# A change to a kernel

A Trainium2 kernel in Tile for eight cores. Each change is traced through the code before it is run; then its result is given, and at the end why.

## The inputs

From the reference program:

~~~python
D_MODEL = 1024
BATCH = 1
SEQ = 1024
DEPTH = 1
N_BRANCH = 4
MIX = D_MODEL // 4
ML_HEADS = 4
ML_DH = MIX // ML_HEADS
ML_CHUNK = 64
GLA_HEADS = 4
GLA_DH = MIX // GLA_HEADS
GLA_RANK = 16
GLA_TAU = 16.0
GLA_CHUNK = 16
CONF_WIDTH = 31
SC_WIDTH = 3
FFN_WIDTH = 3
FFN_HIDDEN = ((8 * D_MODEL // 3 + 255) // 256) * 256
EPS = 1e-6
IN_SPLITS = (
    ("ml_q", MIX), ("ml_k", MIX), ("ml_v", MIX), ("ml_o", MIX),
    ("ml_i", ML_HEADS), ("ml_f", ML_HEADS),
    ("gla_q", MIX), ("gla_k", MIX), ("gla_v", MIX), ("gla_r", MIX), ("gla_a", GLA_RANK),
    ("conf", 2 * MIX),
    ("sc", 3 * MIX),
    ("gate", N_BRANCH * D_MODEL),
)
IN_WIDTH = sum(w for _, w in IN_SPLITS)
kernel_name = "hybrid_gated_mlstm_gla_conformer_shortconv_block"
_drawn_inputs = setup_float32
def setup_float32(seed: int = 0) -> dict:
    key = jax.random.key(0)
    keys = list(jax.random.split(key, 40))
    def nrm(shape, scale):
        return jax.random.normal(keys.pop(), shape, jnp.float32) * scale
    L = DEPTH
    D = D_MODEL
    return {
        "x": nrm((BATCH, SEQ, D), 1.0),
        "c": nrm((BATCH, D), 1.0),
        "ada_w": nrm((L, D, 6 * D), 0.5 * D ** -0.5),
        "ada_b": nrm((L, 6 * D), 0.02),
        "tm_pre_g": 1.0 + nrm((L, D), 0.05),
        "tm_post_g": 1.0 + nrm((L, D), 0.05),
        "cm_pre_g": 1.0 + nrm((L, D), 0.05),
        "cm_post_g": 1.0 + nrm((L, D), 0.05),
        "w_in": nrm((L, D, IN_WIDTH), D ** -0.5),
        "ml_i_bias": nrm((L, ML_HEADS), 0.1),
        "ml_f_bias": 3.0 + nrm((L, ML_HEADS), 0.5),
        "ml_norm_g": 1.0 + nrm((L, MIX), 0.05),
        "w_ml_out": nrm((L, MIX, D), MIX ** -0.5),
        "gla_w_a2": nrm((L, GLA_RANK, MIX), GLA_RANK ** -0.5),
        "gla_a_bias": nrm((L, MIX), 0.1),
        "gla_norm_g": 1.0 + nrm((L, MIX), 0.05),
        "w_gla_out": nrm((L, MIX, D), MIX ** -0.5),
        "conf_dw_w": nrm((L, CONF_WIDTH, MIX), CONF_WIDTH ** -0.5),
        "conf_dw_b": nrm((L, MIX), 0.02),
        "conf_ln_g": 1.0 + nrm((L, MIX), 0.05),
        "conf_ln_b": nrm((L, MIX), 0.02),
        "w_conf_out": nrm((L, MIX, D), MIX ** -0.5),
        "conf_out_b": nrm((L, D), 0.02),
        "sc_dw_w": nrm((L, SC_WIDTH, MIX), SC_WIDTH ** -0.5),
        "w_sc_out": nrm((L, MIX, D), MIX ** -0.5),
        "merge_gate_b": nrm((L, N_BRANCH * D), 0.02),
        "w_o": nrm((L, D, D), D ** -0.5),
        "ffn_w_up": nrm((L, D, 2 * FFN_HIDDEN), D ** -0.5),
        "ffn_dw_w": nrm((L, FFN_WIDTH, 2 * FFN_HIDDEN), FFN_WIDTH ** -0.5),
        "ffn_w_down": nrm((L, FFN_HIDDEN, D), FFN_HIDDEN ** -0.5),
    }
def setup_float32(seed=0):
    import zlib
    import numpy as np
    out = dict(_drawn_inputs(seed))
    spreads = {}
    factors = {'tm_post_g': 3.828,
     'cm_pre_g': 2.903,
     'cm_post_g': 3.894,
     'ml_i_bias': 64.0,
     'ml_norm_g': 8.0,
     'gla_a_bias': 8.0,
     'gla_norm_g': 8.0,
     'conf_dw_b': 8.0,
     'conf_ln_g': 8.0,
     'conf_ln_b': 40.845,
     'conf_out_b': 29.215,
     'merge_gate_b': 8.0}
    for name, (base, spread) in spreads.items():
        noise = np.random.default_rng([zlib.crc32(name.encode()), seed]).standard_normal(out[name].shape)
        drawn = base * np.exp(spread * noise) if base else spread * noise
        out[name] = __import__('jax').numpy.asarray(drawn.astype(out[name].dtype))
    for name, factor in factors.items():
        out[name] = (out[name] * factor).astype(out[name].dtype)
    return out
def setup_inputs():
    return {k: jnp.asarray(v).astype(jnp.bfloat16) for k, v in setup_float32(0).items()}
~~~

## The kernel

This version passes the check below. Parts that the changes do not touch are left out, as marked.

~~~python
import numpy as np
import ml_dtypes
import concourse.bass as bass
import concourse.tile as tile
from concourse import mybir
from concourse import replica_groups as rgm
from concourse.libnrt import PhysicalAddress
BF = mybir.dt.bfloat16
F = mybir.dt.float32
I16 = mybir.dt.int16
A = mybir.ActivationFunctionType
O = mybir.AluOpType
X = mybir.AxisListType.X
ds = bass.ds
G8 = [list(range(8))]
EPS = 1e-6
NEG = -1e30
HW = 352
def input_shard_spec():
    return {
        "c": (None, ("core_a", "core_b", "hbm")),
        "ada_w": (None, ("core_a", "core_b", "hbm"), None),
    }
# ... lines 24 to 44 left out
def kernel(tc, ins, outs):
    nc = tc.nc
    V, S, P, T = nc.vector, nc.scalar, nc.gpsimd, nc.tensor
# ... lines 48 to 54 left out
    with tc.sbuf_pool(name="sb", bufs=1) as sb, tc.sbuf_pool(name="rot", bufs=2) as rot, \
            tc.psum_pool(name="ps", bufs=1) as ps:
        def psum(shape, dt, tag, bufs, name):
            return ps.tile(shape, dt, tag=tag, bufs=bufs, name=name)
        def mm(shape, name, dt=F):
            return psum(shape, dt, "mm", 4, name)
        def sm(shape, name, dt=F):
            return psum(shape, dt, "sm", 4, name)
        def t_(shape, dt, name, **k):
            return sb.tile(shape, dt, name=name, **k)
        live = []
        cap_now = [3.3]
        def ld(out, in_, cost=0.0, q=None, cap=None):
            cap = cap or cap_now[0]
            d = (q or nc.sync).dma_start(out=out, in_=in_)
            if cost:
                tot = 0.0
                for prev, c_ in reversed(live):
                    tot += c_
                    if tot >= cap:
                        tc.add_manual_dep(d.ins, prev.ins.name,
# ... lines 76 to 80 left out
        def v128(name):
            return ins[name][0, :].rearrange("(r c) -> r c", c=128)
# ... lines 83 to 88 left out
        xh = [t_([128, 4, 1024], BF, f"x_sb{h}", tag=f"bigA{h}") for h in range(2)]
# ... lines 90 to 106 left out
        cob = t_([128, 1024], BF, "cob")
        x_own = t_([128, 1024], BF, "x_own")
        ada_r = t_([128, 4096], BF, "ada_r", tag="w_up_s")
        ident, ones, negm = cb[:, 0, :], cb[:, 1, :], cb[:, 2, :]
        ndexp, ones4, d4 = cf[:, 0:512], cf[:, 512:640], cf[:, 640:644]
        oneh, ngm, nj0 = co[:, 0:8], co[:, 8:16], co[:, 16:24]
        def load_x(q):
            for tt in (2 * q, 2 * q + 1):
                ld(xh[tt // 4][:, tt % 4, :], x_d[:, tt, :], 0.8)
        def load_w1(j):
            ld(w1[j][:], w_in[:, :, ds(offs[j], 128)], 1.5)
        def load_wg(b):
            for k in (0, 4):
                ld(wg[b][:, k:k + 4], w_in[:, k:k + 4, ds(pid * 128 + 3352 + 1024 * b, 128)], 0.75)
# ... lines 121 to 126 left out
        def row(r0, n, src):
            ld(R3[r0:r0 + n, :], src)
# ... lines 129 to 159 left out
        epsh = t_([128, 8], F, "epsh")
        epsc = t_([128, 1], F, "epsc")
        cbias = t_([128, 2], F, "cbias")
        nz = t_([4, 128], F, "nz")
# ... lines 164 to 167 left out
        pay = t_([128, 140], F, "pay")
        sA = t_([128, 8, 128], BF, "sA")
        sB = t_([128, 8, 128], BF, "sB")
        sC = t_([128, 8, 160], BF, "sC")
        rA = t_([128, 8, 128], BF, "rA")
        rB = t_([128, 8, 128], BF, "rB")
        rC = t_([128, 8, 160], BF, "rC")
        V.memset(warm_in[:], 0.0)
        V.memset(R2[:], 0.0)
        V.memset(cob[:], 0.0)
        V.memset(on1[:], 1.0)
        V.memset(epsh[:], -0.5)
        V.memset(epsc[:], EPS)
        V.memset(cbias[:, 0:1], EPS)
        V.memset(cbias[:, 1:2], float(np.log(0.5)))
# ... lines 183 to 188 left out
        V.memset(pay[:, 139:140], 0.0)
        V.memset(sC[:, 0, 0:32], 0.0)
        keep = tc.keep_in_program_order
        keep(S.preload_act_table_set("natural_log_exp_and_others"))
        def a2a(dst, src, pat="R p S f -> S p R f"):
            with tc.collective(replica_groups=G8, shared_outs=[dst], sems=1) as cc:
                inc = cc.remote_dma_broadcast_einops(dst, src, remote_sem=cc.sems[0], rearrange=pat)
                cc.wait_inc(cc.sems[0], inc, acquire=[dst])
        def ag(dst, src):
            with tc.collective(replica_groups=G8, shared_outs=[dst], sems=1) as cc:
                inc = cc.remote_dma_broadcast_einops(dst, src, remote_sem=cc.sems[0], repeat="R p f -> S p R f")
                cc.wait_inc(cc.sems[0], inc, acquire=[dst])
        ET = mybir.EngineType
        with tc.manual_schedule(engines={ET.PE, ET.Activation, ET.DVE, ET.Pool}):
            ce = t_([128, 4], F, "ce")
            S.activation(ce[:, 0:1], c_sb[:], A.Exp, scale=-1.0)
            V.tensor_scalar(out=ce[:, 1:2], in0=ce[:, 0:1], scalar1=1.0, scalar2=None, op0=O.add)
            V.reciprocal(ce[:, 2:3], ce[:, 1:2])
            cs = t_([128, 1], BF, "cs")
            V.tensor_tensor(out=cs[:], in0=ce[:, 2:3], in1=c_sb[:], op=O.mult)
            def mod_mm(w, n, name):
                pm = sm([128, 32], "pm" + name)
                for i in range(n):
                    T.matmul(pm[:, i:i + 1], w[:, 128 * i:128 * i + 128], cs[:], start=True, stop=True)
                mine = t_([128, n], F, "mm" + name)
                V.tensor_copy(mine[:], pm[:, 0:n])
                ev = t_([128, 8, n], F, "me" + name)
                res = t_([128, n], F, "mr" + name)
                def fin(bias):
                    V.tensor_reduce(out=res[:], in_=ev[:].rearrange("p r i -> p i r"), axis=X, op=O.add)
                    V.tensor_tensor(out=res[:], in0=res[:], in1=bias, op=O.add)
                return res, ev, mine, fin
            mod_t, ev_t, mine_t, fin_t = mod_mm(ada_t, 16, "t")
            ag(ev_t[:], mine_t[:])
            wbg = t_([128, 8, 256], BF, "wbg", tag="ada_t")
            ld(wbg[:], w_in[:, :, 2584:2840], 1.6)
            def to_cols(R, n, name):
                v = t_([128, n], F, name)
                pv = sm([128, n], "pv", BF)
                T.transpose(pv[:], R[0:n, :], ident[0:n, 0:n])
                V.tensor_copy(v[:], pv[:])
                return v
            v0 = to_cols(R0, 56, "v0")
            G1 = t_([128, 8], F, "G1")
            SH1 = mod_t[:, 0:8]
            ssq = t_([128, 8], F, "ssq")
            lnx = t_([128, 8], F, "lnx")
            rs = t_([128, 8], F, "rs")
            hTf = t_([128, 8, 1024], BF, "hT", tag="bigB0")
            hTh = [hTf[:, 4 * i:4 * i + 4, :] for i in range(2)]
            def sq_a(tt):
                jk = rot.tile([128, 1024], BF, name="jk", tag="jk")
                S.activation(jk[:], xh[tt // 4][:, tt % 4, :], A.Square, accum_out=ssq[:, tt:tt + 1])
            def sq_v(tt):
                jv = rot.tile([128, 1024], BF, name="jv", tag="jk")
                V.scalar_tensor_tensor(out=jv[:], in0=xh[tt // 4][:, tt % 4, :], scalar=1.0, in1=xh[tt // 4][:, tt % 4, :],
                                       op0=O.mult, op1=O.mult, accum_out=ssq[:, tt:tt + 1])
            def rstd_x(q):
                sl = slice(2 * q, 2 * q + 2)
                S.activation(lnx[:, sl], ssq[:, sl], A.Ln, scale=1.0 / 1024, bias=epsc[:])
                S.activation(rs[:, sl], lnx[:, sl], A.Exp, scale=-0.5)
            def x_scale(q):
                h = q // 2
                for tt in (2 * q, 2 * q + 1):
                    V.tensor_scalar(out=xh[h][:, tt % 4, :], in0=xh[h][:, tt % 4, :], scalar1=rs[:, tt:tt + 1], scalar2=None, op0=O.mult)
            def x_tr(h):
                px = []
                for kp in range(4):
                    p_ = (mm if h == 0 else sm)([128, 2, 512], "px", BF)
                    if h == 1 and kp == 0:
                        for _ in range(44):
                            T.transpose(p_[:, 0, 0:128], warm_in[:, 0:128], ident)
                    for k2 in range(2):
                        kt = 2 * kp + k2
                        for tt in range(4):
                            T.transpose(p_[:, k2, 128 * tt:128 * tt + 128], xh[h][:, tt, 128 * kt:128 * kt + 128], ident)
                        px.append(p_[:, k2, :])
                return px
            def ev_x(h, px, kt, on_act=False):
                o = hTh[kt // 4][:, kt % 4, 512 * h:512 * h + 512]
                if on_act:
                    S.activation(o, px[kt], A.Identity, scale=G1[:, kt:kt + 1], bias=SH1[:, kt:kt + 1])
                else:
                    V.tensor_scalar(out=o, in0=px[kt], scalar1=G1[:, kt:kt + 1], scalar2=SH1[:, kt:kt + 1],
                                    op0=O.mult, op1=O.add)
            def warm(n):
                pw = mm([128, 512], "warm")
                for i in range(n):
                    T.matmul(pw[:], ident, warm_in[:], start=True, stop=True)
            warm(8)
            sq_a(0)
            sq_v(1)
            rstd_x(0)
            sq_a(2)
            sq_v(3)
            rstd_x(1)
            x_scale(0)
            x_scale(1)
            sq_v(5)
            pvw = sm([128, 68], "pvw", BF)
            T.transpose(pvw[:], R1[:], ident[0:68, 0:68])
            cw = t_([128, 68], BF, "cw")
            V.tensor_copy(cw[:, 0:6], pvw[:, 0:6])
            V.tensor_scalar(out=cw[:, 6:68], in0=pvw[:, 6:68], scalar1=0.5, scalar2=None, op0=O.mult)
            fin_t(v0[:, 8:24])
            V.scalar_tensor_tensor(out=G1[:], in0=mod_t[:, 8:16], scalar=1.0, in1=v0[:, 0:8], op0=O.add, op1=O.mult)
            px0 = x_tr(0)
            sq_a(4)
            sq_a(6)
            rstd_x(2)
            sq_a(7)
            rstd_x(3)
            x_scale(2)
            ev_x(0, px0, 0)
            x_scale(3)
            px1 = x_tr(1)
            for kt in range(1, 8):
                ev_x(0, px0, kt, kt in (2, 3, 6, 7))
            for kt in range(8):
                ev_x(1, px1, kt, kt in (2, 3, 6, 7))
            hTo = t_([128, 8, 128], BF, "hTo")
            V.tensor_copy(hTo[:, 0:4], hTh[0][:, :, ds(pid * 128, 128)])
            S.activation(hTo[:, 4:8], hTh[1][:, :, ds(pid * 128, 128)], A.Copy)
            hv = t_([128, 16], F, "hv")
            dg = t_([128, 68, 128], BF, "dg", tag="bigD")
            def diag(eng, i0):
                eng.tensor_tensor(out=dg[:, i0:i0 + 4, :], in0=ident.unsqueeze(1).to_broadcast([128, 4, 128]),
                                  in1=cw[:, i0:i0 + 4].unsqueeze(2).to_broadcast([128, 4, 128]), op=O.mult)
            for i0 in range(0, 32, 4):
                diag(P, i0)
            cap_now[0] = 1.5
            load_wg(1)
            load_wg(0)
            ld(cob[0:1, :], ins["conf_out_b"][:, :])
            for q in range(4):
                ld(ada_r[:, 1024 * q:1024 * q + 1024], ada_d[:, 2048 + 1024 * q:3072 + 1024 * q], 0.8)
            wouts = []
            xa = [t_([128, 4, 1024], BF, f"w_b{h}", tag=f"bigA{h}") for h in range(2)]
            for i, nm in enumerate(("w_sc_out", "w_conf_out", "w_gla_out", "w_ml_out")):
                w = xa[i // 2][:, 2 * (i % 2):2 * (i % 2) + 2, :]
                for k in range(2):
                    ld(w[:, k], ins[nm][0, 128 * k:128 * k + 128, :], 0.8)
                wouts.append(w)
            w_sc, w_conf, w_gla, w_ml = wouts
            w_o = t_([128, 8, 1024], BF, "w_o_s")
            for k in range(8):
                ld(w_o[:, k], ins["w_o"][0, 128 * k:128 * k + 128, :], 0.8)
# ... lines 336 to 340 left out
            w_dn = []
            def load_dn(j, tag):
                r0, r1 = ((0, 128), (128, 256), (256, 352))[j]
                w = t_([128, 8, 1024], BF, f"w_dn{j}", tag=tag)
                for s4 in range(8):
                    ld(w[0:r1 - r0, s4], dn_d[r0:r1, s4, :], 0.8)
                w_dn.append(w)
            def proj(w, h, name, k0=0, k1=8, p_=None):
                p_ = p_ or mm([128, 512], name)
                for kt in range(k0, k1):
                    T.matmul(p_[:], w[:, kt, :], hTh[kt // 4][:, kt % 4, 512 * h:512 * h + 512], start=kt == 0, stop=kt == 7)
                return p_
            def toks(p_):
                return p_[:].rearrange("p (s t) -> p s t", s=4)
            gs = [t_([128, 8, 128], BF, f"gs{i}") for i in range(4)]
            gr = [t_([128, 8, 128], BF, f"gr{i}") for i in range(4)]
            def gate(b, h):
                return proj(wg[b], h, "p2")
            def gate_fin(b, h, p2):
                S.activation(gs[b][:, 4 * h:4 * h + 4, :], toks(p2), A.Tanh, scale=0.5, bias=hv[:, b:b + 1])
            def a2a_many(pairs):
                with tc.collective(replica_groups=G8, shared_outs=[d[:] for d, _, _ in pairs], sems=len(pairs)) as cc:
                    incs = []
                    for i, (d, s_, kind) in enumerate(pairs):
                        kw = {"rearrange": "R p S f -> S p R f"} if kind else {"repeat": "R p f -> S p R f"}
                        incs.append(cc.remote_dma_broadcast_einops(d[:], s_[:], remote_sem=cc.sems[i], **kw))
                    for i, (d, _, _) in enumerate(pairs):
                        cc.wait_inc(cc.sems[i], incs[i], acquire=[d[:]])
# ... lines 369 to 440 left out
            def decay(i):
                n = 32 * (i + 1)
                V.tensor_tensor(out=D3[:, :, o3[i]:o3[i] + n], in0=bg[:, :, n - 1:n].to_broadcast([128, 2, n]), in1=bg[:, :, 0:n], op=O.subtract)
# ... lines 444 to 450 left out
            PW = t_([128, 4, 128], BF, "PW")
# ... lines 452 to 581 left out
            GM = t_([128, 10, 8], F, "GM")
# ... lines 583 to 591 left out
            L = t_([128, 6, 8], F, "Lw")
# ... lines 593 to 611 left out
            def prods(eng, c0, n, w_, j0, j1):
                nj = j1 - j0
                eng.tensor_tensor(out=prod[:, j0:j1, c0:c0 + 2 * n].rearrange("p j (a e) -> p j a e", a=2),
                                  in0=stb[:, j0:j1, c0:c0 + 2 * n].rearrange("p j (a e) -> p j a e", a=2),
                                  in1=w_[:, :, j0:j1].rearrange("p a j -> p j a").unsqueeze(3).to_broadcast([128, nj, 2, n]), op=O.mult)
# ... lines 617 to 629 left out
            def conv(i):
                for k in range(31):
                    T.matmul(pc[:, i, :], dg[:, 6 + 2 * k + i, :], cu[:, i, 2 + k:130 + k], start=k == 0, stop=k == 30)
# ... lines 633 to 652 left out
            tsl = [slice(0, 64), slice(64, 128)]
            def branch(b, w, u):
                pys = []
                for hh in range(2):
                    py = mm([128, 4, 128], "py")
                    for k4 in range(4):
                        kt = 4 * hh + k4
                        for i in range(2):
                            T.matmul(py[:, k4, :], w[:, i, 128 * kt:128 * kt + 128], u[:, i, :], start=i == 0,
                                     stop=(i == 1 and b != 2))
                        if b == 2:
                            T.matmul(py[:, k4, :], cob[:, 128 * kt:128 * kt + 128], ones, start=False, stop=True)
                    pys.append(py)
                return pys
            def gated(b, pys, hh, t=slice(0, 128)):
                hs = slice(4 * hh, 4 * hh + 4)
                V.scalar_tensor_tensor(out=mg[b][:, hs, t], in0=gr[b][:, hs, t], scalar=1.0, in1=pys[hh][:, :, t], op0=O.add, op1=O.mult)
            pX = sm([128, 4, 65], "pX")
            for h in range(4):
                a, b = h // 2, h % 2
                T.matmul(pX[:, h, :], qzm[:, a, b, :], Cst[:, 65 * a:65 * a + 65], start=True, stop=True)
            pO = sm([128, 4, 64], "pO")
            for h in range(4):
                a, b = h // 2, h % 2
                T.matmul(pO[:, h, :], ATg[:, h, :], vtg[:, 64 * h:64 * h + 64], start=True, stop=False)
                T.matmul(pO[:, h, :], qI[:, a, b, :], Cst[:, 130 + 64 * a:194 + 64 * a], start=False, stop=True)
            pct = sm([128, 2, 128], "pct", BF)
            for i in range(2):
                T.transpose(pct[:, i, :], cd[:, i, :], ident)
            gate_fin(2, 1, p21)
            H = t_([128, 8, 64], F, "H")
            hq = t_([128, 8, 64], F, "hq")
            den = t_([128, 2, 4], F, "den")
            hss = t_([128, 2, 8], F, "hss")
            hs2 = t_([128, 8], F, "hs2")
            Hn = t_([128, 8, 64], BF, "Hn")
            uT = t_([128, 4, 128], BF, "uT")
            S.activation(H[:, 4:8], pO[:], A.Copy)
            S.activation(hq[:, 4:8], pO[:], A.Square)
            bst = t_([128, 6], F, "bst")
            bag = t_([128, 4], F, "bag")
            V.tensor_tensor(out=hx[:, 1], in0=pX[:], in1=ex3[:, 1].unsqueeze(2).to_broadcast([128, 4, 65]), op=O.mult)
            V.bn_stats(bst[:], pct[:].rearrange("p a c -> p (a c)"))
            V.bn_aggr(bag[:, 0:2], bst[:])
# ... lines 697 to 702 left out
            V.reciprocal(den[:, 1], den[:, 0])
            V.tensor_tensor(out=H[:, 0:4], in0=hx[:, 0, :, 0:64], in1=den[:, 1].unsqueeze(2).to_broadcast([128, 4, 64]), op=O.mult)
            S.activation(hq[:, 0:4], H[:, 0:4], A.Square)
            V.tensor_reduce(out=hss[:, 0, 4:8], in_=hq[:, 4:8], axis=X, op=O.add)
            V.tensor_scalar(out=hs2[:, 4:8], in0=hss[:, 0, 4:8], scalar1=1.0 / 64, scalar2=EPS, op0=O.mult, op1=O.add)
            V.tensor_reduce(out=hss[:, 0, 0:4], in_=hq[:, 0:4], axis=X, op=O.add)
            V.tensor_scalar(out=hs2[:, 0:4], in0=hss[:, 0, 0:4], scalar1=1.0 / 64, scalar2=EPS, op0=O.mult, op1=O.add)
            P.tensor_tensor(out=hss[:, 1], in0=hs2[:], in1=epsh[:], op=O.pow)
            cn = t_([128, 256], BF, "cn")
            V.tensor_scalar(out=cn[:], in0=pct[:].rearrange("p a c -> p (a c)"), scalar1=bag[:, 0:1], scalar2=bag[:, 3:4],
                            op0=O.subtract, op1=O.mult)
            xTo = t_([128, 8, 128], BF, "xTo")
            pxo = sm([128, 8, 128], "pxo", BF)
            for k in range(8):
                T.transpose(pxo[:, k, :], x_own[:, 128 * k:128 * k + 128], ident)
            S.activation(xTo[:], pxo[:], A.Copy)
            y3 = branch(3, w_sc, us)
            for hh in range(2):
                gated(3, y3, hh)
            p10 = gate(1, 0)
            gate_fin(1, 0, p10)
            for i in range(4):
                S.activation(og[:, i, :], og[:, i, :], A.Identity, scale=hv[:, 4 + i:5 + i], bias=hv[:, 4 + i:5 + i])
            V.tensor_tensor(out=og[:, 2:4], in0=og[:, 2:4], in1=rB[:, 6:8, :], op=O.mult)
            fin_r(v0[:, 24:56])
            Gp = t_([128, 8], F, "Gp")
            V.tensor_tensor(out=Gp[:], in0=mod_r[:, 0:8], in1=v1[:, 8:16], op=O.mult)
            G2 = t_([128, 8], F, "G2")
            V.scalar_tensor_tensor(out=G2[:], in0=mod_r[:, 16:24], scalar=1.0, in1=v1[:, 16:24], op0=O.add, op1=O.mult)
            SH2 = mod_r[:, 8:16]
            Gc = t_([128, 8], F, "Gc")
            V.tensor_tensor(out=Gc[:], in0=mod_r[:, 24:32], in1=v1[:, 24:32], op=O.mult)
            V.tensor_tensor(out=Hn[:], in0=H[:], in1=hss[:, 1].unsqueeze(2).to_broadcast([128, 8, 64]), op=O.mult)
            p11 = gate(1, 1)
            gate_fin(1, 1, p11)
            a2a_many([(gr[2], gs[2], 1), (gr[1], gs[1], 1)])
            pcn = sm([128, 2, 128], "pcn", BF)
            for i in range(2):
                T.transpose(pcn[:, i, :], cn[:, 128 * i:128 * i + 128], ident)
            cv = t_([128, 2, 128], F, "cv")
            for i in range(2):
                S.activation(cv[:, i, :], pcn[:, i, :], A.Identity, scale=hv[:, 8 + i:9 + i], bias=hv[:, 10 + i:11 + i])
            ct2 = t_([128, 2, 128], F, "ct2")
            S.activation(ct2[:], cv[:], A.Tanh)
            pu = sm([128, 4, 128], "pu", BF)
            for i in range(4):
                T.transpose(pu[:, i, :], Hn[:, 2 * i:2 * i + 2, :].rearrange("p a b -> p (a b)"), ident)
            V.tensor_tensor(out=uT[:], in0=pu[:], in1=og[:], op=O.mult)
            p00 = gate(0, 0)
            gate_fin(0, 0, p00)
            uc = t_([128, 2, 128], BF, "uc")
            V.scalar_tensor_tensor(out=uc[:], in0=ct2[:], scalar=1.0, in1=cv[:], op0=O.add, op1=O.mult)
            p01 = gate(0, 1)
            gate_fin(0, 1, p01)
            a2a_many([(gr[0], gs[0], 1)])
            keep(S.preload_act_table_set("natural_log_exp_and_others"))
            bc = [128, 8, 64]
            GB = [t_([128, 8, 64], BF, f"GB{i}", tag=("D1", "PW", "ATm")[i]) for i in range(3)]
            for i, g_ in enumerate((Gp[:], G2[:], SH2)):
                S.activation(GB[i][:], g_.unsqueeze(2).to_broadcast(bc), A.Copy)
            y1 = branch(1, w_gla, uT[:, 2:4])
            load_dn(1, "bigB0")
            for hh in range(2):
                gated(1, y1, hh)
            V.tensor_tensor(out=mg[3][:], in0=mg[3][:], in1=mg[1][:], op=O.add)
            y2 = branch(2, w_conf, uc)
            for hh in range(2):
                gated(2, y2, hh)
            y0 = branch(0, w_ml, uT[:, 0:2])
            V.tensor_tensor(out=mg[1][:], in0=mg[3][:], in1=mg[2][:], op=O.add)
            for t in tsl:
                for hh in range(2):
                    gated(0, y0, hh, t)
                V.tensor_tensor(out=mg[0][:, :, t], in0=mg[0][:, :, t], in1=mg[1][:, :, t], op=O.add)
            xsq = t_([128, 8, 128], BF, "xsq", tag="H")
            S.activation(xsq[:], xTo[:], A.Square)
            pxx = sm([128, 128], "pxx")
            for k in range(8):
                T.matmul(pxx[:], ones, xsq[:, k, :], start=k == 0, stop=k == 7)
            sxx = t_([128, 128], F, "sxx")
            S.activation(sxx[:], pxx[:], A.Copy)
            def warm_on(rhs, n):
                pw = sm([128, 512], "warm")
                for i in range(n):
                    T.matmul(pw[:], ident, rhs, start=True, stop=True)
            warm_on(mg[1][:, 0:4, :], 3)
            mgd = mg[0]
            x1h = t_([128, 8, 128], BF, "x1h", tag="prod")
            h2a = [t_([128, 2, 8, 4, 64], BF, f"h2a{i}", tag=f"bigA{i}") for i in range(2)]
            h2 = t_([128, 2, 8, 64], BF, "h2", tag="mg1")
            ysq = t_([128, 2, 8, 64], BF, "ysq", tag="hq")
            wsq = t_([128, 2, 8, 64], BF, "wsq", tag="H")
            wx = t_([128, 2, 8, 64], BF, "wx", tag="gs2")
            wy = t_([128, 2, 8, 64], BF, "wy", tag="gs3")
            x1g = t_([128, 2, 8, 64], BF, "x1g", tag="gs1")
            rst = t_([128, 4, 2, 64], F, "rst")
            qd = t_([128, 2, 64], F, "qd")
            def w_o_part(h, hh):
                p3 = mm([128, 4, 64], "p3")
                for d4_ in range(4):
                    d = 4 * hh + d4_
                    for kt in range(8):
                        T.matmul(p3[:, d4_, :], w_o[:, kt, 128 * d:128 * d + 128], mgd[:, kt, tsl[h]], start=kt == 0, stop=kt == 7)
                return p3
            def colsum(sq):
                pq = sm([128, 64], "pq")
                for k in range(8):
                    T.matmul(pq[:], ones, sq[:, k, :], start=k == 0, stop=k == 7)
                return pq
            def rstd(src, i, scale, bias):
                S.activation(rst[:, i, 0, :], src, A.Ln, scale=scale, bias=cbias[:, 0:1])
                if bias is None:
                    S.activation(rst[:, i, 1, :], rst[:, i, 0, :], A.Exp, scale=-0.5)
                else:
                    S.activation(rst[:, i, 1, :], rst[:, i, 0, :], A.Exp, scale=-0.5, bias=bias)
                return rst[:, i, 1, :]
            def rows_(r_, n=8):
                return r_.unsqueeze(1).to_broadcast([128, n, 64])
            def post_sq(h, p3):
                a, b = slice(0, 4), slice(4, 8)
                S.activation(ysq[:, h, a], p3[0][:], A.Square)
                V.tensor_tensor(out=wy[:, h, b], in0=p3[1][:], in1=GB[0][:, b], op=O.mult)
                S.activation(ysq[:, h, b], p3[1][:], A.Square)
                V.tensor_tensor(out=wy[:, h, a], in0=p3[0][:], in1=GB[0][:, a], op=O.mult)
                S.activation(wsq[:, h], wy[:, h], A.Square)
                V.tensor_tensor(out=wx[:, h], in0=wy[:, h], in1=xTo[:, :, tsl[h]], op=O.mult)
            def post(h):
                py_ = colsum(ysq[:, h])
                r1 = rstd(py_[:], h, 0.25 / 1024, cbias[:, 1:2])
                yield
                pc_ = colsum(wx[:, h])
                pw_ = colsum(wsq[:, h])
                q = qd[:, h]
                V.tensor_tensor(out=q, in0=pw_[:], in1=r1, op=O.mult)
                V.scalar_tensor_tensor(out=q, in0=pc_[:], scalar=2.0, in1=q, op0=O.mult, op1=O.add)
                V.tensor_tensor(out=q, in0=q, in1=r1, op=O.mult)
                V.tensor_tensor(out=q, in0=q, in1=sxx[:, tsl[h]], op=O.add)
                V.tensor_scalar(out=q, in0=q, scalar1=0.0, scalar2=None, op0=O.max)
                r2 = rstd(q, 2 + h, 1.0 / 1024, None)
                V.tensor_tensor(out=wy[:, h], in0=wy[:, h], in1=rows_(r1), op=O.mult)
                V.tensor_tensor(out=x1h[:, :, tsl[h]], in0=wy[:, h], in1=xTo[:, :, tsl[h]], op=O.add)
                V.tensor_tensor(out=x1g[:, h], in0=x1h[:, :, tsl[h]], in1=GB[1][:], op=O.mult)
                for c in range(2):
                    ks = slice(4 * c, 4 * c + 4)
                    V.tensor_tensor(out=h2[:, h, ks], in0=x1g[:, h, ks], in1=rows_(r2, 4), op=O.mult)
                    V.tensor_tensor(out=h2[:, h, ks], in0=h2[:, h, ks], in1=GB[2][:, ks], op=O.add)
                dst = [h2a[h][:, c].rearrange("p s k t -> p s (k t)") for c in range(2)]
                src = [h2[:, h, 4 * c:4 * c + 4].rearrange("p k t -> p (k t)") for c in range(2)]
                with tc.collective(replica_groups=G8, shared_outs=dst, sems=2) as cc:
                    incs = [cc.remote_dma_broadcast_einops(dst[c], src[c], remote_sem=cc.sems[c], repeat="R p f -> S p R f") for c in range(2)]
                    for c in range(2):
                        cc.wait_inc(cc.sems[c], incs[c], acquire=[dst[c]])
            x1t = [t_([66, 1024], BF, f"x1t{h}", tag=("hx", "x1t1")[h]) for h in range(2)]
            def x1_tr(h):
                n = 62 if h == 0 else 66
                px1_ = sm([128, 8, 128], "px1", BF)
                for o_, t in ((0, slice(2, 64)),) if h == 0 else ((0, slice(64, 128)), (64, slice(0, 2))):
                    for d in range(8):
                        T.transpose(px1_[o_:o_ + t.stop - t.start, d, :], x1h[:, d, t], ident)
                S.activation(x1t[h][0:n, :], px1_[0:n].rearrange("p a b -> p (a b)"), A.Copy)
            p3a = [w_o_part(0, 0), w_o_part(0, 1)]
            p3b = [w_o_part(1, 0)]
            post_sq(0, p3a)
            post0 = post(0)
            next(post0)
            p3b.append(w_o_part(1, 1))
            load_dn(2, "w_o_s")
            for _ in post0:
                pass
            post_sq(1, p3b)
            x1_tr(0)
            warm_on(h2[:, 0].rearrange("p k t -> p (k t)"), 4)
            def rest():
                for _ in post(1):
                    pass
            v2 = to_cols(R2, 18, "v2")
            U = [[t_([128, 1160], BF, f"U{j}{g}", tag=(f"w1_{j}", f"wg{j}")[g]) for g in range(2)] for j in range(3)]
            for j in range(3):
                for g in range(2):
                    V.memset(U[j][g][:, 0:66], 0.0)
                    V.memset(U[j][g][:, 1090:1092], 0.0)
            sa_tags = (("sA", "sB", "sC"), ("gr2", "gr3", "wg3"))
            ra_tags = (("rA", "rB", "rC"), ("x_own", "hTo", "mg0"))
            NT = (62, 66)
            def up(h, j, between=None):
                M = 128 if j < 2 else 96
                accs = []
                pus = [mm([128, 8, 64], "pup") for g in range(2)]
                for c, g in ((0, 0), (0, 1), (1, 0), (1, 1)) if between else ((0, 0), (1, 0), (0, 1), (1, 1)):
                        if between and (c, g) == (1, 0):
                            between()
                        for kt in range(4 * c, 4 * c + 4):
                            T.matmul(pus[g][0:M], w_up[:, kt, g, 128 * j:128 * j + M], h2a[h][:, c, :, kt % 4, :], start=kt == 0, stop=kt == 7)
                for g in range(2):
                    pu_ = pus[g]
                    u = U[j][g]
                    S.activation(u[0:M, 66:1090].rearrange("p (s t) -> p s t", s=8)[:, :, tsl[h]], pu_[0:M], A.Copy)
                    if h == 0:
                        base = u[0:M, 66:1090].rearrange("p (s t) -> p s t", s=8)
                        w_ = [base[:, :, 2 - k:64 - k] for k in range(3)]
                        nw, n = 8, 62
                    else:
                        w_ = [u[0:M, 2 - k:1154 - k].rearrange("p (w i) -> p w i", w=9)[:, :, 0:66] for k in range(3)]
                        nw, n = 9, 66
                    acc = t_([128, nw, n], BF, f"acc{h}{j}{g}", tag=f"gs{2 * (j % 2) + g}")
                    wv = v2[0:M, 9 * g + 3 * j:9 * g + 3 * j + 3]
                    a_ = acc[0:M]
                    S.activation(a_, w_[0], A.Copy, scale=wv[:, 2:3])
                    V.scalar_tensor_tensor(out=a_, in0=w_[1], scalar=wv[:, 1:2], in1=a_, op0=O.mult, op1=O.add)
                    V.scalar_tensor_tensor(out=a_, in0=w_[2], scalar=wv[:, 0:1], in1=a_, op0=O.mult, op1=O.add)
                    accs.append(acc)
                sl_ = t_(accs[0].shape, BF, f"sl{h}{j}", tag=f"gr{j % 2}")
                sa = t_([128, 8, NT[h]], BF, f"sa{h}{j}", tag=sa_tags[h][j])
                ra = t_([128, 8, NT[h]], BF, f"ra{h}{j}", tag=ra_tags[h][j])
                if M < 128:
                    V.memset(sa[96:128], 0.0)
                S.activation(sl_[0:M], accs[0][0:M], A.Silu)
                if h == 0:
                    V.tensor_tensor(out=sa[0:M], in0=sl_[0:M], in1=accs[1][0:M], op=O.mult)
                else:
                    V.tensor_tensor(out=sa[0:M, :, 0:64], in0=sl_[0:M, 1:9, 0:64], in1=accs[1][0:M, 1:9, 0:64], op=O.mult)
                    V.tensor_tensor(out=sa[0:M, :, 64:66], in0=sl_[0:M, 0:8, 64:66], in1=accs[1][0:M, 0:8, 64:66], op=O.mult)
                a2a(ra[:], sa[:])
                return ra
# ... lines 927 to 949 left out
            def down_mm(h, acts, p_, d0, n_d):
                for d in range(d0, d0 + n_d):
                    for j in range(3):
                        M = 128 if j < 2 else 96
                        for s in range(8):
                            T.matmul(p_[:, d - d0, 0:NT[h]], w_dn[j][0:M, s, 128 * d:128 * d + 128], acts[j][0:M, s, :],
                                     start=(j == 0 and s == 0), stop=(j == 2 and s == 7))
            rcol = t_([128, 2, 2], F, "rcol")
            def down_sq(h, p_, d0, n_d):
                n, sl = NT[h], slice(d0, d0 + n_d)
                S.activation(fsq[:, sl, 0:n], p_[:, :, 0:n], A.Square)
                V.tensor_tensor(out=ob[h][:, sl], in0=p_[:, :, 0:n], in1=Gc[:, sl].unsqueeze(2).to_broadcast([128, n_d, n]), op=O.mult)
            dps = {}
            def down_tr(h, d0, n_d):
                n = NT[h]
                if h not in dps:
                    dps[h] = (sm([128, 8, 128], "po", BF), sm([128, 8], "pqf"))
                po, pq = dps[h]
                for k in range(d0, d0 + n_d):
                    T.matmul(pq[0:n, 0:1], fsq[:, k, 0:n], ones[:, 0:1], start=k == 0, stop=k == 7)
                for d in range(d0, d0 + n_d):
                    T.transpose(po[0:n, d, :], ob[h][:, d, :], ident)
            def down_fin(h):
                n = NT[h]
                po, pq = dps[h]
                S.activation(rcol[0:n, h, 0:1], pq[0:n, 0:1], A.Ln, scale=1.0 / 1024, bias=cbias[0:n, 0:1])
                S.activation(rcol[0:n, h, 1:2], rcol[0:n, h, 0:1], A.Exp, scale=-0.5)
                for c in range(2):
                    cs_ = slice(512 * c, 512 * c + 512)
                    V.scalar_tensor_tensor(out=ot[h][0:n, cs_], in0=po[0:n, 4 * c:4 * c + 4, :].rearrange("p a b -> p (a b)"),
                                           scalar=rcol[0:n, h, 1:2], in1=x1t[h][0:n, cs_], op0=O.mult, op1=O.add)
                gather0(list(land[h]), [ot[h][0:n, 512 * c:512 * c + 512] for c in range(2)])
                for c in range(2):
                    cs_ = slice(512 * c, 512 * c + 512)
                    fo = land[h][c]
                    if h == 0:
                        nc.sync.dma_start(out=out_r[2:64, :, cs_], in_=fo[0:62])
                    else:
                        nc.sync.dma_start(out=out_r[64:128, :, cs_], in_=fo[0:64])
                        nc.sync.dma_start(out=out_r[0:2, :, cs_], in_=fo[64:66])
            actA = [up(0, 0, rest), up(0, 1), up(0, 2)]
            x1_tr(1)
            actB = [up(1, j) for j in range(3)]
            keep(S.preload_act_table_set("natural_log_exp_and_others"))
            pda = mm([128, 8, 64], "pda")
            down_mm(0, actA, pda, 0, 8)
            down_sq(0, pda, 0, 8)
            pdb = [mm([128, 6, 66], "pdb0"), mm([128, 2, 66], "pdb1")]
            down_mm(1, actB, pdb[0], 0, 3)
            down_tr(0, 0, 8)
# ... lines 1000 to 1008 left out
~~~

## The check

Each version is built for the chip and then run in the instruction-level simulator with its race detector on. The run must end, and the outputs must be finite and agree with the reference within bounds. A version can fail by a data race, a semaphore race, a deadlock, NaN or inf, wrong values, a read of memory that it has not written, or a refusal by the build. The simulator fills memory that was never written with NaN and refuses most reads of bytes that still belong to an earlier tile. Tile gives a tile its slot at its first write; tiles of one tag take their slots in the order in which the code first writes them, while other ready work may be reordered; a deadlock over slots is found when the kernel is built.

## Change 1, to the kernel above

~~~diff
--- before.py
+++ after.py
@@ -206,6 +206,26 @@
             V.reciprocal(ce[:, 2:3], ce[:, 1:2])
             cs = t_([128, 1], BF, "cs")
             V.tensor_tensor(out=cs[:], in0=ce[:, 2:3], in1=c_sb[:], op=O.mult)
+            G1 = t_([128, 8], F, "G1")
+            ssq = t_([128, 8], F, "ssq")
+            lnx = t_([128, 8], F, "lnx")
+            rs = t_([128, 8], F, "rs")
+            hTf = t_([128, 8, 1024], BF, "hT", tag="bigB0")
+            hTh = [hTf[:, 4 * i:4 * i + 4, :] for i in range(2)]
+            def sq_a(tt):
+                jk = rot.tile([128, 1024], BF, name="jk", tag="jk")
+                S.activation(jk[:], xh[tt // 4][:, tt % 4, :], A.Square, accum_out=ssq[:, tt:tt + 1])
+            def sq_v(tt):
+                jv = rot.tile([128, 1024], BF, name="jv", tag="jk")
+                V.scalar_tensor_tensor(out=jv[:], in0=xh[tt // 4][:, tt % 4, :], scalar=1.0, in1=xh[tt // 4][:, tt % 4, :],
+                                       op0=O.mult, op1=O.mult, accum_out=ssq[:, tt:tt + 1])
+            def rstd_x(q):
+                sl = slice(2 * q, 2 * q + 2)
+                S.activation(lnx[:, sl], ssq[:, sl], A.Ln, scale=1.0 / 1024, bias=epsc[:])
+                S.activation(rs[:, sl], lnx[:, sl], A.Exp, scale=-0.5)
+            sq_a(0)
+            sq_v(1)
+            rstd_x(0)
             def mod_mm(w, n, name):
                 pm = sm([128, 32], "pm" + name)
                 for i in range(n):
@@ -229,24 +249,7 @@
                 V.tensor_copy(v[:], pv[:])
                 return v
             v0 = to_cols(R0, 56, "v0")
-            G1 = t_([128, 8], F, "G1")
             SH1 = mod_t[:, 0:8]
-            ssq = t_([128, 8], F, "ssq")
-            lnx = t_([128, 8], F, "lnx")
-            rs = t_([128, 8], F, "rs")
-            hTf = t_([128, 8, 1024], BF, "hT", tag="bigB0")
-            hTh = [hTf[:, 4 * i:4 * i + 4, :] for i in range(2)]
-            def sq_a(tt):
-                jk = rot.tile([128, 1024], BF, name="jk", tag="jk")
-                S.activation(jk[:], xh[tt // 4][:, tt % 4, :], A.Square, accum_out=ssq[:, tt:tt + 1])
-            def sq_v(tt):
-                jv = rot.tile([128, 1024], BF, name="jv", tag="jk")
-                V.scalar_tensor_tensor(out=jv[:], in0=xh[tt // 4][:, tt % 4, :], scalar=1.0, in1=xh[tt // 4][:, tt % 4, :],
-                                       op0=O.mult, op1=O.mult, accum_out=ssq[:, tt:tt + 1])
-            def rstd_x(q):
-                sl = slice(2 * q, 2 * q + 2)
-                S.activation(lnx[:, sl], ssq[:, sl], A.Ln, scale=1.0 / 1024, bias=epsc[:])
-                S.activation(rs[:, sl], lnx[:, sl], A.Exp, scale=-0.5)
             def x_scale(q):
                 h = q // 2
                 for tt in (2 * q, 2 * q + 1):
@@ -276,15 +279,12 @@
                 for i in range(n):
                     T.matmul(pw[:], ident, warm_in[:], start=True, stop=True)
             warm(8)
-            sq_a(0)
-            sq_v(1)
-            rstd_x(0)
+            x_scale(0)
             sq_a(2)
             sq_v(3)
             rstd_x(1)
-            x_scale(0)
+            sq_v(5)
             x_scale(1)
-            sq_v(5)
             pvw = sm([128, 68], "pvw", BF)
             T.transpose(pvw[:], R1[:], ident[0:68, 0:68])
             cw = t_([128, 68], BF, "cw")
@@ -711,16 +711,9 @@
             cn = t_([128, 256], BF, "cn")
             V.tensor_scalar(out=cn[:], in0=pct[:].rearrange("p a c -> p (a c)"), scalar1=bag[:, 0:1], scalar2=bag[:, 3:4],
                             op0=O.subtract, op1=O.mult)
-            xTo = t_([128, 8, 128], BF, "xTo")
-            pxo = sm([128, 8, 128], "pxo", BF)
-            for k in range(8):
-                T.transpose(pxo[:, k, :], x_own[:, 128 * k:128 * k + 128], ident)
-            S.activation(xTo[:], pxo[:], A.Copy)
-            y3 = branch(3, w_sc, us)
-            for hh in range(2):
-                gated(3, y3, hh)
             p10 = gate(1, 0)
             gate_fin(1, 0, p10)
+            V.tensor_tensor(out=Hn[:], in0=H[:], in1=hss[:, 1].unsqueeze(2).to_broadcast([128, 8, 64]), op=O.mult)
             for i in range(4):
                 S.activation(og[:, i, :], og[:, i, :], A.Identity, scale=hv[:, 4 + i:5 + i], bias=hv[:, 4 + i:5 + i])
             V.tensor_tensor(out=og[:, 2:4], in0=og[:, 2:4], in1=rB[:, 6:8, :], op=O.mult)
@@ -732,7 +725,6 @@
             SH2 = mod_r[:, 8:16]
             Gc = t_([128, 8], F, "Gc")
             V.tensor_tensor(out=Gc[:], in0=mod_r[:, 24:32], in1=v1[:, 24:32], op=O.mult)
-            V.tensor_tensor(out=Hn[:], in0=H[:], in1=hss[:, 1].unsqueeze(2).to_broadcast([128, 8, 64]), op=O.mult)
             p11 = gate(1, 1)
             gate_fin(1, 1, p11)
             a2a_many([(gr[2], gs[2], 1), (gr[1], gs[1], 1)])
@@ -744,14 +736,14 @@
                 S.activation(cv[:, i, :], pcn[:, i, :], A.Identity, scale=hv[:, 8 + i:9 + i], bias=hv[:, 10 + i:11 + i])
             ct2 = t_([128, 2, 128], F, "ct2")
             S.activation(ct2[:], cv[:], A.Tanh)
+            p00 = gate(0, 0)
+            gate_fin(0, 0, p00)
+            uc = t_([128, 2, 128], BF, "uc")
+            V.scalar_tensor_tensor(out=uc[:], in0=ct2[:], scalar=1.0, in1=cv[:], op0=O.add, op1=O.mult)
             pu = sm([128, 4, 128], "pu", BF)
             for i in range(4):
                 T.transpose(pu[:, i, :], Hn[:, 2 * i:2 * i + 2, :].rearrange("p a b -> p (a b)"), ident)
             V.tensor_tensor(out=uT[:], in0=pu[:], in1=og[:], op=O.mult)
-            p00 = gate(0, 0)
-            gate_fin(0, 0, p00)
-            uc = t_([128, 2, 128], BF, "uc")
-            V.scalar_tensor_tensor(out=uc[:], in0=ct2[:], scalar=1.0, in1=cv[:], op0=O.add, op1=O.mult)
             p01 = gate(0, 1)
             gate_fin(0, 1, p01)
             a2a_many([(gr[0], gs[0], 1)])
@@ -760,20 +752,14 @@
             GB = [t_([128, 8, 64], BF, f"GB{i}", tag=("D1", "PW", "ATm")[i]) for i in range(3)]
             for i, g_ in enumerate((Gp[:], G2[:], SH2)):
                 S.activation(GB[i][:], g_.unsqueeze(2).to_broadcast(bc), A.Copy)
-            y1 = branch(1, w_gla, uT[:, 2:4])
-            load_dn(1, "bigB0")
+            y3 = branch(3, w_sc, us)
             for hh in range(2):
-                gated(1, y1, hh)
-            V.tensor_tensor(out=mg[3][:], in0=mg[3][:], in1=mg[1][:], op=O.add)
-            y2 = branch(2, w_conf, uc)
-            for hh in range(2):
-                gated(2, y2, hh)
-            y0 = branch(0, w_ml, uT[:, 0:2])
-            V.tensor_tensor(out=mg[1][:], in0=mg[3][:], in1=mg[2][:], op=O.add)
-            for t in tsl:
-                for hh in range(2):
-                    gated(0, y0, hh, t)
-                V.tensor_tensor(out=mg[0][:, :, t], in0=mg[0][:, :, t], in1=mg[1][:, :, t], op=O.add)
+                gated(3, y3, hh)
+            xTo = t_([128, 8, 128], BF, "xTo")
+            pxo = sm([128, 8, 128], "pxo", BF)
+            for k in range(8):
+                T.transpose(pxo[:, k, :], x_own[:, 128 * k:128 * k + 128], ident)
+            S.activation(xTo[:], pxo[:], A.Copy)
             xsq = t_([128, 8, 128], BF, "xsq", tag="H")
             S.activation(xsq[:], xTo[:], A.Square)
             pxx = sm([128, 128], "pxx")
@@ -781,20 +767,44 @@
                 T.matmul(pxx[:], ones, xsq[:, k, :], start=k == 0, stop=k == 7)
             sxx = t_([128, 128], F, "sxx")
             S.activation(sxx[:], pxx[:], A.Copy)
+            def branch_t(b, w, u, t):
+                py = mm([128, 8, 64], "py")
+                for kt in range(8):
+                    for i in range(2):
+                        T.matmul(py[:, kt, :], w[:, i, 128 * kt:128 * kt + 128], u[:, i, t], start=i == 0, stop=(i == 1 and b != 2))
+                    if b == 2:
+                        T.matmul(py[:, kt, :], cob[:, 128 * kt:128 * kt + 128], ones[:, 0:64], start=False, stop=True)
+                return py
+            def gated_t(b, py, t):
+                V.scalar_tensor_tensor(out=mg[b][:, :, t], in0=gr[b][:, :, t], scalar=1.0, in1=py[:], op0=O.add, op1=O.mult)
+            def add_t(a, b, t):
+                V.tensor_tensor(out=mg[a][:, :, t], in0=mg[a][:, :, t], in1=mg[b][:, :, t], op=O.add)
+            def branches(t):
+                return [branch_t(1, w_gla, uT[:, 2:4], t), branch_t(2, w_conf, uc, t), branch_t(0, w_ml, uT[:, 0:2], t)]
+            def merge(ys, t):
+                gated_t(1, ys[0], t)
+                add_t(1, 3, t)
+                gated_t(2, ys[1], t)
+                add_t(1, 2, t)
+                gated_t(0, ys[2], t)
+                add_t(0, 1, t)
+            yA = branches(tsl[0])
+            merge(yA, tsl[0])
+            load_dn(1, "bigB0")
             def warm_on(rhs, n):
                 pw = sm([128, 512], "warm")
                 for i in range(n):
                     T.matmul(pw[:], ident, rhs, start=True, stop=True)
-            warm_on(mg[1][:, 0:4, :], 3)
+            warm_on(mg[1][:, :, 0:64], 3)
             mgd = mg[0]
             x1h = t_([128, 8, 128], BF, "x1h", tag="prod")
             h2a = [t_([128, 2, 8, 4, 64], BF, f"h2a{i}", tag=f"bigA{i}") for i in range(2)]
-            h2 = t_([128, 2, 8, 64], BF, "h2", tag="mg1")
+            h2 = t_([128, 2, 8, 64], BF, "h2", tag="gr3")
             ysq = t_([128, 2, 8, 64], BF, "ysq", tag="hq")
             wsq = t_([128, 2, 8, 64], BF, "wsq", tag="H")
-            wx = t_([128, 2, 8, 64], BF, "wx", tag="gs2")
-            wy = t_([128, 2, 8, 64], BF, "wy", tag="gs3")
-            x1g = t_([128, 2, 8, 64], BF, "x1g", tag="gs1")
+            wx = t_([128, 2, 8, 64], BF, "wx", tag="sA")
+            wy = t_([128, 2, 8, 64], BF, "wy", tag="sB")
+            x1g = t_([128, 2, 8, 64], BF, "x1g", tag="sC")
             rst = t_([128, 4, 2, 64], F, "rst")
             qd = t_([128, 2, 64], F, "qd")
             def w_o_part(h, hh):
@@ -832,6 +842,7 @@
                 yield
                 pc_ = colsum(wx[:, h])
                 pw_ = colsum(wsq[:, h])
+                yield
                 q = qd[:, h]
                 V.tensor_tensor(out=q, in0=pw_[:], in1=r1, op=O.mult)
                 V.scalar_tensor_tensor(out=q, in0=pc_[:], scalar=2.0, in1=q, op0=O.mult, op1=O.add)
@@ -861,20 +872,27 @@
                         T.transpose(px1_[o_:o_ + t.stop - t.start, d, :], x1h[:, d, t], ident)
                 S.activation(x1t[h][0:n, :], px1_[0:n].rearrange("p a b -> p (a b)"), A.Copy)
             p3a = [w_o_part(0, 0), w_o_part(0, 1)]
-            p3b = [w_o_part(1, 0)]
             post_sq(0, p3a)
             post0 = post(0)
             next(post0)
-            p3b.append(w_o_part(1, 1))
-            load_dn(2, "w_o_s")
+            next(post0)
+            yB = branches(tsl[1])
             for _ in post0:
                 pass
-            post_sq(1, p3b)
             x1_tr(0)
+            merge(yB, tsl[1])
             warm_on(h2[:, 0].rearrange("p k t -> p (k t)"), 4)
-            def rest():
+            def mid_b():
+                p3b = sm([128, 8, 64], "p3b")
+                for d in range(8):
+                    for kt in range(8):
+                        T.matmul(p3b[:, d, :], w_o[:, kt, 128 * d:128 * d + 128], mgd[:, kt, tsl[1]], start=kt == 0, stop=kt == 7)
+                load_dn(2, "w_o_s")
+                post_sq(1, [p3b[:, 0:4], p3b[:, 4:8]])
+            def end_b():
                 for _ in post(1):
                     pass
+                keep(S.preload_act_table_set("silu_and_others"))
             v2 = to_cols(R2, 18, "v2")
             U = [[t_([128, 1160], BF, f"U{j}{g}", tag=(f"w1_{j}", f"wg{j}")[g]) for g in range(2)] for j in range(3)]
             for j in range(3):
@@ -987,7 +1005,7 @@
                     else:
                         nc.sync.dma_start(out=out_r[64:128, :, cs_], in_=fo[0:64])
                         nc.sync.dma_start(out=out_r[0:2, :, cs_], in_=fo[64:66])
-            actA = [up(0, 0, rest), up(0, 1), up(0, 2)]
+            actA = [up(0, 0, mid_b), up(0, 1, end_b), up(0, 2)]
             x1_tr(1)
             actB = [up(1, j) for j in range(3)]
             keep(S.preload_act_table_set("natural_log_exp_and_others"))
~~~

### Trace

1. Hunks in order.
- Setup: `G1`, `ssq`, `lnx`, `rs`, `hTf`, `sq_a`, `sq_v`, `rstd_x` move above `mod_mm`; the first squares and `rstd_x(0)` run before it.
- After `warm(8)`: `x_scale(0)` goes earlier, and `sq_v(5)` precedes `x_scale(1)`.
- `Hn` moves up; `xTo`/`pxo` and `y3` move below `GB`; `uc` precedes `uT`.
- Branches 1, 2 and 0 become token halves: `branch_t`, `gated_t`, `add_t`, one "mm" bank of [128,8,64] each; `load_dn(1)` follows `merge(yA)`.
- Tags: `h2` mg1→gr3, `wx`→sA, `wy`→sB, `x1g`→sC.
- `post` gains a yield; `yB` sits inside post0; `p3b` becomes one "sm" bank in `mid_b`; `end_b` runs in `up(0, 1, …)` and preloads a Silu set.

2. Setup. `sq_a(0)` and `sq_v(1)` read `xh[0]`, filled by `load_x`. `rstd_x(0)` reads `ssq[:,0:2]`, just written, and `epsc`, memset earlier. `x_scale(0)` overwrites `xh` in place after both squares and after `rs[:,0:2]`. `rstd_x(1)` has columns 2 and 3. `sq_v(5)` writes column 5, read by `rstd_x(2)` later. `jk` has two slots, and each tile has one writer and no reader. Every name is bound before use; `SH1` stays below `mod_t`. Closed.

3. Middle. `Hn` reads `H` and `hss[:,1]`, both produced above it. `uc` needs `ct2` and `cv`; `pu` needs `Hn`. PE order is p10, p11, pcn, p00, pu, p01, and no producer lies behind its consumer. `H` is last read by `Hn`, so `xsq` (tag H) may take that slot. `xTo` and `sxx` are written before `post_sq(0)`. The definitions of `us` and `mg` are left out.

4. Merge arithmetic. Before: (mg3+mg1)+mg2, then +mg0. Now: mg1+=mg3, mg1+=mg2, mg0+=mg1, per half. `mg[3]` is full-width from `gated(3, …)`. For b==2, `stop` falls on the `cob` matmul with `ones[:, 0:64]`: out [128,64], K=128. One [128,8,64] fp32 tile is 8·64·4 = 2048 bytes, one bank. Each kt group finishes before the next `start`, so clearing the bank's bits destroys no open sum.

5. "mm" slots, four. Allocation order: y3a, y3b, yA1, yA2, yA0, p3a0, p3a1, yB1, yB2, yB0, pus00 pair, pus01 pair. yA0 waits for y3a, p3a0 for y3b, p3a1 for yA1: all released by `gated` or `merge(yA)`. yB1 and yB2 follow yA2 and yA0; yB0 follows p3a0, released by `post_sq(0)`. The pus00 pair follow p3a1 and yB1; the pus01 pair follow yB2 and yB0, released in `merge(yB)`, which precedes `up(0,0)`. No cycle.

6. "sm" slots, four: warm, post0's three sums, px1, warm, pv, p3b, then post(1)'s three. p3b follows pc_, read by post0's `scalar_tensor_tensor`. The last three follow px1, warm and pv, all finished earlier. No cycle either.

7. Can `h2a[0]` overwrite weights still needed by the second half? `w_sc` and `w_conf` lie in bigA0. `yB = branches(tsl[1])` reads `w_conf` before post0 resumes into its collective. `w_gla` and `w_ml` lie in bigA1, filled only by post(1). The slot release covers the yB reads. `load_dn(1, "bigB0")` comes after the last `proj`; `load_dn(2, "w_o_s")` comes after p3b's 64 matmuls.

8. Tag sA is the suspicious one: `sa_tags[0][0]` is "sA", so sa00 is first written at the end of `up(0,0)`, yet `wx[:,1]` is read by `colsum(wx[:, h])` in `end_b`, inside `up(0,1)`. DVE therefore halts at sa00 until a PE read that stands later in the code. Is there a cycle? Before that read PE needs: the rest of `up(0,0)`; the c=0 matmuls of `up(0,1)` (`w_up`, `h2a[0]`, free pus01 banks); `colsum(ysq[:,1])`, whose data came from ACT in `mid_b`; and `wx[:,1]`, written by DVE in `mid_b`. None comes after sa00 on DVE, and the "sm" slots are free by step 6. PE reads `wx`, sA is released, sa00 proceeds. The wait resolves as long as other engines' work may run ahead, which the slot rule allows.

9. The other moved tags. `wy` (sB) is used by DVE to the end of post(1), before sa01. `x1g` (sC) ends before sa02; its 2048 bytes fit sC's 2560. `h2` in gr3 starts after `gated(3)` read `gr[3]`, and its last send precedes sa11. acc00 takes gs0 and gs1, which `x1g` no longer holds. sl00 (gr0) and sa10 (gr2) are first written after `merge(yB)` reads those tiles. The first tenants of sA to sC are sent in left-out lines.

10. `p3b` bank. `post_sq(1)` lets ACT square `p3b[:, 0:4]` while DVE reads `p3b[:, 4:8]`, formerly two banks. The Trainium skill (PSUM page) says any two engines on one bank and quadrant collide, reads included. Both halves are one tile, and Tile orders same-bank pairs of two engines within a tensor. That costs time only. The pus00 groups left open across `mid_b` are in other banks, so p3b's `start` does not clear their bits.

11. Generators: two `next(post0)` calls stop after `pw_`, and the loop finishes the rest; `post(1)` runs both yields in `end_b`. ACT now goes Silu (up00), Ln/Exp (end_b), Silu. The skill's ScalarE page says a compiler pass places a load before each activation that needs one. The existing Silu already had no explicit preload. "silu_and_others" is a new set name the pages do not list: a small build risk.

12. `warm_on(mg[1][:, :, 0:64], 3)` streams 8·64 = 512 columns, written by `merge(yA)`; its result is unused. `merge(yB)` writes other columns.

13. Weighing: no access lacks a writer or an order. The riskiest is sa00 on sA against the later read of `wx[:,1]`; it closes because `colsum(wx[:, h])` needs nothing behind sa00. Residual risk is a slot deadlock there, or unseen tags of `mg`. The forecast is that the version passes.

Verdict before the run: it passes the check (chance of passing: 71 in 100).

### Result

The version passed the check.

## Why change 1 passed

A near version deadlocked:

~~~text
concourse.bass_interp.DeadlockException: Deadlock detected!
Tile w_dn2_1575 (needed by I-1576, InstDMACopy from kernel.py::69) is waiting for a slot of tag 'w_o_s' of pool 'sb' (bufs=1); all of that tag's slots are held by w_o_s_473.
Tile h2_1261 (needed by I-1441, InstTensorTensor from kernel.py::858) is waiting for a slot of tag 'mg1' of pool 'sb' (bufs=1); all of that tag's slots are held by mg1_999.
If the tiles on a line above must be live at the same time, raise bufs= for their tag or give some of them another tag.
Core 0, ins I-1442, InstTensorTensor from kernel.py::859 deadlocked waiting for instruction I-1441, InstTensorTensor from kernel.py::858 to complete in instruction I-1442
[cut]
~~~

From that version to this one:

~~~diff
--- before.py
+++ after.py
@@ -800,5 +800,5 @@
             x1h = t_([128, 8, 128], BF, "x1h", tag="prod")
             h2a = [t_([128, 2, 8, 4, 64], BF, f"h2a{i}", tag=f"bigA{i}") for i in range(2)]
-            h2 = t_([128, 2, 8, 64], BF, "h2", tag="mg1")
+            h2 = t_([128, 2, 8, 64], BF, "h2", tag="gr3")
             ysq = t_([128, 2, 8, 64], BF, "ysq", tag="hq")
             wsq = t_([128, 2, 8, 64], BF, "wsq", tag="H")
~~~

The easiest place to break is the slot that `h2` takes. Its first write, `V.tensor_tensor(out=h2[:, h, ks], in0=x1g[:, h, ks], ...)`, runs when post0 resumes. `merge(yB, tsl[1])`, which writes and reads the second half of `mg[1]`, stands later in the code on the same engine, whose order the manual schedule fixes.

With `tag="mg1"` that first write needs a slot whose holder is released only by those later instructions. The near version's message says so: `h2_1261` waits for tag `mg1`, held by `mg1_999`. The `w_dn2_1575` wait on `w_o_s_473` is likely a consequence: the `p3b` matmuls, last readers of `w_o`, need `mgd` from the same merge.

`tag="gr3"` prevents this. The last printed reader of `gr[3]` is `gated(3, y3, hh)`, earlier on DVE, so nothing behind `h2` is needed. In the kernel before the change `mg1` was safe because both halves were merged before `post(0)`.

The deciding rule, from the check's text and the message: a tile gets its slot at its first write, and a one-slot tag must be released first.

On a chip. No chip run of this version is shown, and a pass in the simulator leaves that open.

The trace in hindsight. The forecast was right. Step 9 decided it: "`h2` in gr3 starts after `gated(3)` read `gr[3]`" is the protecting fact, though it does not say why `mg1` would have failed. Recounted: 2048 bytes for `x1g` against 2560 for sC, 512 columns in `warm_on`, and the reuse order of both four-slot PSUM tags agree with the code. Step 13 ranked sa00 on sA first; the pass settles that doubt and the silu set name in step 11. Left-out lines: the definitions of `us` and `mg` in step 3, the first tenants of sA to sC in step 9.

To carry over. When a computation is split into halves and one half moves later, check each tile that reuses a one-slot tag: its first write must not precede, on an in-order engine, the last accesses of the old tile.
